# A change to a kernel

A Trainium2 kernel in raw Bass. Each change is traced through the code before it is run; then its result is given, and at the end why.

## The inputs

From the reference program:

~~~python
D_MODEL = 1024
BATCH = 1
SEQ = 512
DEPTH = 2
N_MIX_HEADS = 16
HEAD_DIM = D_MODEL // N_MIX_HEADS
N_HEADS_DIL = 6
DILATED_PAIRS = ((128, 1), (512, 4), (2048, 16))
N_HEADS_DIFF = 4
DIFF_QK_DIM = HEAD_DIM // 2
N_HEADS_SB = 6
D_MIX = (N_HEADS_DIL + N_HEADS_DIFF + N_HEADS_SB) * HEAD_DIM
IN_SIZES = (N_HEADS_DIL * HEAD_DIM,) * 3 + (N_HEADS_DIFF * 2 * DIFF_QK_DIM,) * 2 + (N_HEADS_DIFF * HEAD_DIM,) + (N_HEADS_SB * HEAD_DIM,) * 3
D_IN = sum(IN_SIZES)
D_FF = 2816
Q_BLOCK = 128
NORM_EPS = 1e-6
N_NORMS = 6
D_MIX_2 = D_MODEL
HG_WIDTH = D_MIX_2 // 2
HG_HEAD_DIM = 128
HG_HEADS = HG_WIDTH // HG_HEAD_DIM
HG_CHUNK = 64
NSA_WIDTH = D_MIX_2 - HG_WIDTH
NSA_HEAD_DIM = 64
NSA_HEADS = NSA_WIDTH // NSA_HEAD_DIM
NSA_KV_GROUPS = 2
NSA_HPG = NSA_HEADS // NSA_KV_GROUPS
CMP_BLOCK = 32
CMP_STRIDE = 16
CMP_HIDDEN = 128
SLC_BLOCK = 64
SLC_TOPK = 16
SLC_LOCAL = 2
WINDOW = 512
Q_BLOCK_2 = 64
N_BUCKETS = 32
MAX_DISTANCE = 128
ALPHA = (2.0 * DEPTH) ** 0.25
def setup_inputs(seed=0):
    out = dict(first_inputs(seed))
    for name, value in second_inputs(seed + 1).items():
        if name != "x":
            out[name + "_2"] = value
    return out
def setup_inputs(seed=0):
    import zlib
    import numpy as np
    out = dict(_drawn_inputs(seed))
    spreads = {}
    factors = {'diff_subln_gain': 3.321,
     'hg_lb_param_2': 4.544,
     'hg_norm_w_2': 8.0,
     'cmp_pos_k_2': 64.0,
     'cmp_pos_v_2': 47.011,
     'rel_bias_2': 8.0}
    for name, (base, spread) in spreads.items():
        noise = np.random.default_rng([zlib.crc32(name.encode()), seed]).standard_normal(out[name].shape)
        drawn = base * np.exp(spread * noise) if base else spread * noise
        out[name] = __import__('jax').numpy.asarray(drawn.astype(out[name].dtype))
    for name, factor in factors.items():
        out[name] = (out[name] * factor).astype(out[name].dtype)
    return out
~~~

## The kernel

This version passes the check below. Parts that the changes do not touch are left out, as marked.

~~~python
from contextlib import ExitStack
import math
import numpy as np
import concourse.bass as bass
from concourse import mybir
F32 = mybir.dt.float32
F32R = mybir.dt.float32r
BF16 = mybir.dt.bfloat16
ALU = mybir.AluOpType
ACT = mybir.ActivationFunctionType
AX_X = mybir.AxisListType.X
P = 128
S = 512
NT = S // P
# ... lines 15 to 20 left out
WIDE = KD * P
# ... lines 22 to 29 left out
DH = 64
# ... lines 31 to 34 left out
NSA = 8
# ... lines 36 to 42 left out
        self.tensor, self.width, self.at = tensor, width, 0
# ... lines 44 to 50 left out
def build(nc, t):
    ctx = ExitStack()
    with ctx:
        bank = [ctx.enter_context(nc.psum_tensor(f"bank{i}", [P, 512], F32)) for i in range(8)]
        base = -(-nc.sbuf_base // 64) * 64
        def at(name, floats, shape, dt=F32):
# ... lines 57 to 83 left out
        negR = at("negR", M + MW - 2 * P, [P, 2, P], F32R)
        acc = at("acc", M + MW, [P, S])[:, :]
        mix = at("mix", M, [P, MW])
        projT = mix[:, 0:16 * S].rearrange("p (c s) -> p c s", c=16)
        nsem = {}
        def sem(name):
            nsem[name] = ctx.enter_context(nc.semaphore(name))
            return nsem[name]
        slot_in = [sem(f"slot_in{i}") for i in range(NSLOT)]
        w_hi = sem("w_hi")
        w_lo = sem("w_lo")
        slots_done = sem("slots_done")
        xsq_ready = sem("xsq_ready")
        xsq_summed = sem("xsq_summed")
        acc_steps = sem("acc_steps")
        stat_ready = sem("stat_ready")
        g_scaled = sem("g_scaled")
        h_hi = sem("h_hi")
        gsteps = sem("gsteps")
        o_hi = sem("o_hi")
        tab_in = sem("tab_in")
        g_free = sem("g_free")
        span_in = sem("span_in")
        silu_ready = sem("silu_ready")
        sq_ready = sem("sq_ready")
        sq_used = sem("sq_used")
        ln_ready = sem("ln_ready")
        rs_ready = sem("rs_ready")
        t_ready = sem("t_ready")
        x_ready = sem("x_ready")
        h_ready = sem("h_ready")
        par_in = sem("par_in")
        par_ready = sem("par_ready")
        seq = sem("seq")
        io = sem("io")
        x_in = [sem(f"x_in{i}") for i in range(4)]
        bias_out = ctx.enter_context(nc.semaphore("bias_out"))
        r_steps = sem("r_steps")
        tp_free = sem("tp_free")
        vp_free = sem("vp_free")
        s_ready = sem("s_ready")
        p_max = sem("p_max")
        p_exp = sem("p_exp")
        p_rec = sem("p_rec")
        p_norm = sem("p_norm")
        p_second = sem("p_second")
        p_turn = sem("p_turn")
        p_back = sem("p_back")
        o_ready = sem("o_ready")
        o_taken = sem("o_taken")
        z_ready = sem("z_ready")
        z_abs = sem("z_abs")
        z_exp = sem("z_exp")
        z_ln = sem("z_ln")
        z_sp = sem("z_sp")
        z_cum = sem("z_cum")
        z_parts = sem("z_parts")
        z_w = sem("z_w")
        z_pv = sem("z_pv")
        d_sq = sem("d_sq")
        d_sum = sem("d_sum")
        d_rs = sem("d_rs")
        d_out = sem("d_out")
        y_done = sem("y_done")
        tile_done = sem("tile_done")
        early_out = sem("early_out")
        tab_first = sem("tab_first")
        tab_rest = sem("tab_rest")
        c_ready = sem("c_ready")
        x_scaled = sem("x_scaled")
        mean_out = sem("mean_out")
        mean_kept = sem("mean_kept")
        early_mid = sem("early_mid")
        shift_ready = sem("shift_ready")
        c_sq = sem("c_sq")
        c_sum = sem("c_sum")
        e_ready = sem("e_ready")
        e_sq = sem("e_sq")
        v_ready = sem("v_ready")
        var_ready = sem("var_ready")
# ... lines 164 to 176 stand in the diff
        f_dve = sem("f_dve")
        k_turn = sem("k_turn")
        k_back = sem("k_back")
        suf_ready = sem("suf_ready")
        suf_exp = sem("suf_exp")
        kd_ready = sem("kd_ready")
        lf_parts = sem("lf_parts")
        dec_ready = sem("dec_ready")
        dec_exp = sem("dec_exp")
        q_dec = sem("q_dec")
        k_dec = sem("k_dec")
        a_ready = sem("a_ready")
        a_mask = sem("a_mask")
        u_ready = sem("u_ready")
        st_ready = sem("st_ready")
        ho_ready = sem("ho_ready")
        hsq = sem("hsq")
        hsum = sem("hsum")
        hrs = sem("hrs")
        hout = sem("hout")
        hmix = sem("hmix")
        silu_g = sem("silu_g")
        gate_ready = sem("gate_ready")
        sc = Layout(work, 3072)
        sq = sc.take(2 * S).rearrange("p (b s) -> p b s", b=2)
        lnv = sc.take(S)
        rs = sc.take(S)
        tmp = sc.take(2 * S).rearrange("p (b s) -> p b s", b=2)
        gnext = small[:, 344:352]
        rlog = small[:, 340:344]
        rcol = small[:, 336:340]
        NEG1, MEAN, HEAD_MEAN, NEG_FROM, IDENT, AFTER, MASK = range(7)
        onesD, blk64, negL, ident, negones = (mats[:, i, :] for i in (MEAN, HEAD_MEAN, NEG_FROM, IDENT, NEG1))
        def slot_sem(eng, n, i=0, per=0):
            eng.wait_ge(slot_in[n % NSLOT], i * (16 * per // NSLOT) + 16 * (n // NSLOT + 1))
        def landed(eng, n, i=0, per=0):
            eng.wait_ge(w_lo, i * per + (n + 1))
        spares = set()
        ahead = set()
        by_vector = set()
        def buffer_before(n):
            n -= NSLOT
            while n in spares or n in ahead:
                n -= NSLOT
            return n
        def parts_of(n, per=0):
            if per == 0 and n in spares:
                return spareH[:, :], spareL[:, :]
            if per == 0 and n in ahead:
                return aheadH[:, :], aheadL[:, :]
            return wH[:, n % NSLOT, :], wL[:, n % NSLOT, :]
        def product(eng, out, n, c0, c1, hi, lo, first, last, per=0):
            a, b = (v[:, c0:c1] for v in parts_of(n, per))
            eng.matmul(out, a, hi, start=first, stop=False)
            eng.matmul(out, a, lo, start=False, stop=False)
            return eng.matmul(out, b, hi, start=False, stop=last)
        def load(eng, n, src, width, i=0, per=0):
            if per or n >= NSLOT:
                eng.wait_ge(w_lo, i * per + (n - NSLOT + 1))
            eng.dma_start(ring[:, n % NSLOT, 0:width], src).then_inc(slot_in[n % NSLOT], 16)
        def stream(eng, layer, arr, first, count, n0, width):
            def src(k):
                return arr[bass.ds(layer, 1), bass.ds(k, 1), :, 0:width].rearrange("a b p n -> (a b p) n")
            loops = count // NSLOT
            if loops:
                with eng.Fori(0, loops) as i:
                    for k in range(NSLOT):
                        load(eng, n0 + k, src(i * NSLOT + (first + k)), width, i, NSLOT)
            for k in range(loops * NSLOT, count):
                load(eng, n0 + k, src(first + k), width)
        def stream_down(eng, layer, arr, first, n0):
            with eng.Fori(0, KD // 2) as i:
                for k in range(6):
                    w = DOWN[k % 3] * P
                    load(eng, n0 + k, arr[bass.ds(layer, 1), bass.ds(i * 6 + (first + k), 1), :, 0:w]
                         .rearrange("a b p n -> (a b p) n"), w, i, 6)
        def hi(eng, n, width=WIDE, i=0, per=0):
            if n >= total_slots[0]:
                return
            slot_sem(eng, n, i, per)
# ... lines 257 to 261 left out
        def lo(eng, n, width=WIDE, i=0, per=0):
# ... lines 263 to 274 left out
        def los(eng, a, b):
            for n in range(a, b):
                lo(eng, n, width(n))
        def add_squares(eng, r, m, i=0, per=0):
# ... lines 279 to 291 left out
        def pe_stat_out(eng, r):
            eng.wait_ge(sq_used, 8 * r + 7 + 2)
            eng.matmul(bank[6][:, :], onesD, acc, start=True, stop=False, skip_group_check=True)
            eng.wait_ge(sq_ready, 8 * r + 8)
            eng.matmul(bank[6][:, :], onesD, sq[:, 1, :], start=False, stop=True,
                       skip_group_check=True).then_inc(stat_ready, 1)
        def pe_stat_in(eng, p, columns=False):
            eng.wait_ge(xsq_summed, p + 1)
            if columns:
                for tile in range(NT):
                    eng.matmul(bank[3][:, tile:tile + 1], acc[:, tile * P:(tile + 1) * P],
                               onesD[:, 0:1], start=True, stop=True, skip_group_check=True)
            eng.matmul(bank[6][:, :], onesD, acc, start=True, stop=True).then_inc(stat_ready, 1)
        def act_root(eng, q, eps, on=6):
# ... lines 306 to 312 left out
        def act_split(eng, xr, gains, squares, third=None):
# ... lines 314 to 347 left out
        def dve_post(eng, q, n, g, third, h0=None, gains=None, b=None):
# ... lines 349 to 358 left out
        def pair_of(eng, n, h0, banks=(0, 2)):
            landed(eng, n + 1)
            for kc in range(KD):
# ... lines 362 to 364 left out
                for out, a, b in two:
                    eng.matmul(out, a, hH[:, kc, :], start=(kc == 0), stop=False, skip_group_check=True)
                    eng.matmul(out, b, hH[:, kc, :], start=False, stop=False, skip_group_check=True)
                eng.wait_ge(h_ready, h0 + kc + 1)
                for out, a, b in two:
                    mm = eng.matmul(out, a, hL[:, kc, :], start=False, stop=(kc == KD - 1), skip_group_check=True)
                    if kc == KD - 1:
                        mm.then_inc(slots_done, 1)
        def pe_ffn(eng, c, n0, h0, free, stat=None, norm=None):
# ... lines 374 to 430 left out
        def act_y(eng, r, n1, per_tile, m, i=0, per=0):
# ... lines 432 to 434 left out
        def dve_y(eng, r, m, i=0, per=0):
# ... lines 436 to 444 left out
        def act_silu(eng, c, n0, stat=None, third=False):
# ... lines 446 to 470 left out
        def pool_silu(eng, n0):
            for k in range(0 if n0 else 1, 4):
                lo(eng, n0 + 2 + k)
            with eng.Fori(1, KF // 2) as i:
                for k in range(4):
                    lo(eng, n0 + 2 + k, WIDE, i, 4)
# ... lines 477 to 479 left out
        def act_down(eng, n1, take, within=None):
# ... lines 481 to 493 left out
        def pool_down(eng, n1):
            with eng.Fori(0, KD // 2 - 1) as i:
                for s in range(6):
                    lo(eng, n1 + s + 2, WIDE, i, 6)
            for s in range(6):
                lo(eng, n1 + 3 * (KD - 2) + s + 2, WIDE)
        def act_ffn(eng, c, r, n0, q, third=False):
# ... lines 501 to 534 left out
        def pe_proj_T(eng, n0, a, z, banks, h0=None, stat=None):
# ... lines 536 to 550 left out
        T_SCALES = ([-DH ** -0.5] * 3 + [1.0] * 3 + [-32 ** -0.5] * 2 + [1.0] * 2
                    + [DH ** -0.5] * 3 + [1.0] * 3)
# ... lines 553 to 579 left out
        def pe_proj_N(eng, n0, banks, w=512, per=(2, 2, 2, 2), taken=None):
# ... lines 581 to 596 left out
        def dve_proj_N(eng, n0, banks, dst, w=512, slots=4, scale=None):
# ... lines 598 to 631 left out
        def operands(pair, g, w):
            if pair < DIL // 2:
                return QA + pair, KA + pair, g * DH, (g + 1) * DH
            lo = g * DH + w * 32
            return QB + pair - DIL // 2, KB + pair - DIL // 2, lo, lo + 32
        LAG = 3
        def pe_soft(eng):
            eng.wait_ge(tp_free, T_FIRST)
            def scores(u):
# ... lines 641 to 643 left out
                for k in range(first_map[u], len(maps)):
# ... lines 645 to 647 left out
                    q, kk, lo, hi = operands(pair, g, w)
                    if k >= 4:
                        eng.wait_ge(p_max, k - 3)
                    eng.matmul(bank[k % 4][:, 0:(i + 1) * P], projT[lo:hi, q, i * P:(i + 1) * P],
                               projT[lo:hi, kk, 0:(i + 1) * P], start=True, stop=True).then_inc(s_ready, 1)
# ... lines 653 to 664 left out
            def pv(pair):
# ... lines 666 to 668 left out
                for j in range(NT):
                    for g in range(2):
                        h = 2 * pair + g
                        mm = eng.matmul(bank[HEADS_OUT][g * DH:(g + 1) * DH, j * P:S],
                                        V1[:, j, h * DH:(h + 1) * DH], probT[:, g, j, j * P:S],
                                        start=(j == 0), stop=(j == NT - 1), skip_group_check=True)
# ... lines 675 to 805 left out
        def z_pair(eng, pair, parts=(0, 1, 3, 2)):
# ... lines 807 to 809 left out
            for a in parts:
                c0, c1 = zcols(a, a * P, S)
                for h in heads:
                    lo = (h % 2) * DH
                    eng.matmul(zb(h, a)[:, c0:c1], projT[lo:lo + DH, KC + pair, a * P:(a + 1) * P],
                               projT[lo:lo + DH, QC + pair, a * P:S], start=(a != 3), stop=False,
                               skip_group_check=True)
                for h in heads:
                    mm = eng.matmul(zb(h, a)[:, c0:c0 + P], matsb[:, 0, :], matsb[:, 1, :],
                                    start=False, stop=True, skip_group_check=True)
                    if a == 2:
                        mm.then_inc(z_ready, 1)
        def pe_stick(eng):
            def cum(h):
                for n, b in enumerate(Z_ORDER):
                    eng.wait_ge(z_parts, 8 * h + 2 * n + 2)
                    for a in range(b + 1):
                        c0, c1 = zcols(a, b * P, S)
                        for part in (spH, spL):
                            mm = eng.matmul(zb(h, a)[:, c0:c1], negR[:, 0 if a == b else 1, :],
                                            part[:, h % 2, triangle(b):triangle(b) + (NT - b) * P],
                                            start=False, stop=True, skip_group_check=True)
                mm.then_inc(z_cum, 1)
            def pv(pair):
                eng.wait_ge(z_w, 8 * (pair + 1))
                eng.wait_ge(o_taken, 5 + pair)
                for a in range(NT):
                    for h in (2 * pair, 2 * pair + 1):
                        lo = (h % 2) * DH
                        mm = eng.matmul(bank[7][lo:lo + DH, a * P:S],
                                        V1[:, a, 640 + h * DH:640 + (h + 1) * DH],
                                        wts[:, h % 2, triangle(a):triangle(a) + (NT - a) * P],
                                        start=(a == 0), stop=(a == NT - 1), skip_group_check=True)
# ... lines 843 to 927 left out
        def pe_tile(eng, out, n0, per, m, made, parts_h, parts_l, qs=None):
# ... lines 929 to 943 left out
        def pe_early1(eng, m, qs=None):
# ... lines 945 to 1019 left out
        with nc.Block() as block:
            @block.sync
            def _(sp):
# ... lines 1023 to 1031 left out
                sp.dma_start(t["row"], rows8).then_inc(w_in1, 16)
# ... lines 1033 to 1036 left out
                sp.dma_start(spread, t["row"].unsqueeze(0).broadcast_to([P, NSA, 640])).then_inc(w_in1, 16)
# ... lines 1038 to 1082 left out
        for layer in range(DEPTH):
            with nc.Block() as block:
# ... lines 1085 to 1178 left out
                def _(pool):
# ... lines 1180 to 1184 left out
                    lo(pool, n_next + 2)
            with nc.Block() as block:
                start_layer(block)
        HQ, HGT, NQ, KCM, VCM, KSL, KWI = 0, 4, 8, 12, 13, 14, 15
# ... lines 1189 to 1207 left out
        vcmp = sc.take(128)
        valid = sc.take(1)
        sc.at = -(-sc.at // 8) * 8
# ... lines 1211 to 1215 left out
        sc.at = both_at
# ... lines 1217 to 1291 left out
        def dve_windows(eng, kind):
            if kind == 0:
                eng.wait_ge(tp_free, 2)
            for dst, j, pos_ in ((winK, KCM, posk), (winV, VCM, posv))[kind:kind + 1]:
                for g in range(2):
                    lo = g * DH
                    src = projT[lo:lo + DH, j, :].rearrange("p (n i) -> p i n", i=16)
                    for odd in range(2):
                        out = dst[odd * DH:(odd + 1) * DH, :, g * NCMP:(g + 1) * NCMP]
                        for half in range(2):
                            at_pos = pos_[lo:lo + DH, 16 * half + odd:16 * half + odd + 15:2]
                            eng.tensor_tensor(out[:, 8 * half:8 * half + 8, :],
                                              src[:, odd:odd + 15:2, half:half + NCMP],
                                              at_pos.unsqueeze(2).broadcast_to([DH, 8, NCMP]),
                                              ALU.add).then_inc(win, 1)
        def pe_compress(eng):
# ... lines 1308 to 1310 left out
            for kind, (w1, src) in enumerate(((w1k, winK), (w1v, winV))):
                for i in range(16):
                    mm = eng.matmul(bank[0][:, kind * 64:kind * 64 + 2 * NCMP], w1[:, i, :], src[:, i, :],
                                    start=(i == 0), stop=(i == 15), skip_group_check=True)
            mm.then_inc(c_hid, 1)
        def pe_compress_out(eng):
            eng.wait_ge(c_act, 1)
            for g in range(2):
                eng.matmul(bank[6][g * DH:(g + 1) * DH, 0:NCMP], w2k, chid[:, 0, g * NCMP:(g + 1) * NCMP],
                           start=True, stop=True, skip_group_check=True)
            for r in range(4):
                g = r % 2
                mm = eng.matmul(bank[7][32 * r:32 * r + NCMP, 0:DH], chid[:, 1, g * NCMP:(g + 1) * NCMP], w2v,
                                start=True, stop=True, skip_group_check=True)
# ... lines 1325 to 1330 left out
        def dve_compress(eng):
            eng.wait_ge(c_out, 1)
            eng.tensor_copy(kcmp[:, 0:NCMP], bank[6][:, 0:NCMP]).then_inc(c_done, 1)
            for r in range(4):
                rows_g = slice(32 * r, 32 * r + NCMP)
                eng.tensor_copy(vcmp[rows_g, 0:DH], bank[7][rows_g, 0:DH]).then_inc(c_done, 1)
# ... lines 1337 to 1344 left out
        def act_turn(eng, j):
            eng.wait_ge(slots_done, n_in2 + T2_SLOT[j] + 1)
            p = T2_ORDER[j]
            eng.activation(projT[:, p, :], bank[turn_bank(j)][:, :], ACT.Copy,
                           scale=-DH ** -0.5 if NQ <= p < NQ + 4 else 1.0).then_inc(tp_free, 1)
        def pe_turn(eng, j, kcs=range(KD)):
# ... lines 1351 to 1403 left out
        def pe_hgrn(eng):
# ... lines 1405 to 1418 left out
            def scores(u):
# ... lines 1420 to 1424 left out
                for l in range(LEVELS):
                    eng.matmul(bank[2 + l // 4][:, (l % 4) * P:(l % 4 + 1) * P], KL[:, u % 2, l, :],
                               QR[:, u % 2, l, :], start=True, stop=True, skip_group_check=True)
                eng.matmul(bank[3][:, 3 * P:4 * P], kT[:, h, b * P:(b + 1) * P],
                           projT[:, HQ + h, b * P:(b + 1) * P], start=True, stop=True,
                           skip_group_check=True).then_inc(a_ready, 1)
# ... lines 1431 to 1445 left out
            def output(u):
# ... lines 1447 to 1451 left out
                mm = eng.matmul(o, HV[:, b, h * P:(h + 1) * P], scs[:, u % 2, :], start=True,
                                stop=(b == 0), skip_group_check=True)
                if b:
                    n = 3 * h + b - 1
                    eng.wait_ge(st_ready, n + 1)
                    mm = eng.matmul(o, ST[:, n % 4, :], QI[:, u % 4, :], start=False, stop=True,
                                    skip_group_check=True)
# ... lines 1459 to 1574 left out
        def pool_hgrn(eng):
# ... lines 1576 to 1578 left out
                    eng.wait_ge(hout, h + 1)
                    eng.wait_ge(silu_g, 4)
                    eng.tensor_tensor(full, tmp[:, h % 2, :], full, ALU.mult).then_inc(hmix, 1)
                elif part == 1:
                    eng.wait_ge(hmix, 3 * h + 1)
                    eng.tensor_copy(guH[:, HQ + h, :], full).then_inc(hmix, 1)
                else:
                    eng.wait_ge(hmix, 3 * h + 2)
                    eng.tensor_tensor(guH[:, HGT + h, :], full, guH[:, HQ + h, :], ALU.subtract).then_inc(hmix, 1)
            eng.wait_ge(k_back, 4)
            for u in range(HU + 1):
                if late2_done(u) is not None:
                    n = n_in2 + T2_SLOT[T2_EARLY + late2_done(u)] + 2
                    lo(eng, n, width(n))
                if u >= 9 and (u - 9) % NT < 3:
                    gated((u - 9) // NT, (u - 9) % NT)
            for u in range(HU + 1, HU + 8):
                if (u - 9) % NT < 3:
                    gated((u - 9) // NT, (u - 9) % NT)
        sc.at = both_at
        pslot = [sc.take(4 * S).rearrange("p (w g s) -> p w g s", w=2, g=2) for _ in range(2)]
        pslot.append(mix[:, span_at:span_at + 4 * S].rearrange("p (w g s) -> p w g s", w=2, g=2))
        probS = sc.take(4096)
        probC = projT[:, KCM:KCM + 2, :]
        pslot_c = sc.take(4 * P).rearrange("p (r m n) -> p r m n", r=2, m=2)
        st3 = sc.take(64)
        least, sums, recip = ([st3[:, 6 * (3 * k + r):6 * (3 * k + r) + 6] for r in range(3)] for k in range(3))
        pT = [probS.rearrange("p (w j s) -> p w j s", w=2, j=NT), yflat.rearrange("p (w j s) -> p w j s", w=2, j=NT)]
        NU = 4 * NT
        CMP, SLC, WIN = range(3)
        MADE = ((CMP, 0), (SLC, 1), (CMP, 1), (SLC, 0), (WIN, 1), (WIN, 0))
        READ = ((SLC, 1), (CMP, 0), (CMP, 1), (SLC, 0), (WIN, 1), (WIN, 0))
        WRITTEN = (2, 3, 3, 4, 5, 6)
        FREED = (3, 1, 3, 4, 5, 6)
        def cw(i):
            return 8 * i + 7
        def cmp_slot(u, g):
            hp, i = divmod(u, NT)
            at = 64 * (i % 2) + 32 * g
            return pslot_c[:, hp % 2, i // 2, at:at + cw(i)]
        def score_bank(w, g, m):
            if w == CMP:
                return bank[4][:, 64 * g:64 * g + m]
            return bank[2 * (w - 1) + g][:, 0:m]
        def pe_nsa(eng):
            eng.wait_ge(tp_free, 13)
            eng.wait_ge(dec_exp, 2 * HU)
            eng.wait_ge(a_mask, A_MASKS * HU)
            eng.wait_ge(hout, HG - 1)
            def scores(u):
                hp, i = divmod(u, NT)
                n = (i + 1) * P
                if i == 0:
                    eng.wait_ge(tp_free, 13 + hp)
                for o, (w, g) in enumerate(MADE):
                    lo = g * DH
                    keys = (kcmp[lo:lo + DH, 0:cw(i)], projT[lo:lo + DH, KSL, 0:n], projT[lo:lo + DH, KWI, 0:n])[w]
                    if u:
                        eng.wait_ge(p_max, 6 * (u - 1) + FREED[o])
                    if w == CMP and g == 1:
                        eng.wait_ge(s_ready, 6 * u + 1)
                    eng.matmul(score_bank(w, g, cw(i) if w == CMP else n), projT[lo:lo + DH, NQ + hp, i * P:(i + 1) * P],
                               keys, start=True, stop=True).then_inc(s_ready, 1)
            def turn(u, w):
                i = u % NT
                for g in range(2):
                    eng.wait_ge(p_norm, 4 * u + 2 * (w - 1) + g + 1)
                    if u or w == WIN:
                        eng.wait_ge(p_back, 4 * u + 2 * (w - 2) + g + 1)
                    for j in range(i + 1):
                        mm = eng.transpose(bank[5 + g][:, j * P:(j + 1) * P], pslot[u % 3][:, w - 1, g, j * P:(j + 1) * P],
                                           ident)
                    mm.then_inc(p_turn, 1)
            def turn_cmp(hp):
                eng.wait_ge(c_norm, 4 * hp + 4)
                for m in range(2):
                    mm = eng.transpose(bank[4][:, (2 + m) * P:(3 + m) * P], pslot_c[:, hp % 2, m, :], ident)
                mm.then_inc(c_turn, 1)
            def pv(hp):
                eng.wait_ge(p_back, 16 * (hp + 1))
# ... lines 1659 to 1680 stand in the diff
            scores(1)
            pe_early2(eng, 0, (0, 1, 2))
            eng.wait_ge(hout, HG)
            for u in range(NU):
                if u + 2 < NU:
                    scores(u + 2)
                if u % NT == NT - 1:
                    turn_cmp(u // NT)
                turn(u, SLC)
                if u and u % NT == 0:
                    pv(u // NT - 1)
                if u == 0:
                    pe_early2(eng, 0, (3,))
                if u == 1:
                    eng.wait_ge(early_out, 1)
                    eng.matmul(bank[7][:, :], onesD, early2(0), start=True, stop=True).then_inc(mean_out, 1)
                if u in EARLY2_AT:
                    pe_early2(eng, EARLY2_AT.index(u) + 1)
                turn(u, WIN)
            pv(NSA // 2 - 1)
        EARLY2_AT = (2, 6, 7, 10, 11, 14, 15)
        guess = sq[:, 1, :]
        EARLY_BEFORE = [1 + sum(u < 4 * (hp + 1) for u in EARLY2_AT) for hp in range(NSA // 2)]
        A2 = B2 = 4
        A2_MADE = [(hmix, 3 * h + 3) for h in range(HG)]
        B2_MADE = [(o_taken, 1 + hp) for hp in range(NSA // 2)]
        def early2(m):
            return early[:, m, :] if m < 4 else early_more[:, m - 4, :]
        def pe_early2(eng, m, qs=None):
            if m == 1:
                eng.wait_ge(mean_kept, 1)
            elif m:
                eng.wait_ge(early_out, m)
            elif qs[0] == 0:
                eng.wait_ge(hrs, 2 * HG - 1)
            for k, hp in enumerate(range(3)):
                if m == 1 + sum(u < 4 * (hp + 1) for u in EARLY2_AT):
                    eng.wait_ge(o_taken, hp + 1)
            pe_tile(eng, bank[7][:, :], n_out2, A2, m, A2_MADE, [guH[:, HQ + h, :] for h in range(HG)],
                    [guH[:, HGT + h, :] for h in range(HG)], qs)
        def dve_early2(eng, m):
            eng.wait_ge(*tile_end(n_out2, A2, m, 0))
            eng.scalar_tensor_tensor(early2(m), xT[:, m, :], ALPHA, bank[7][:, :],
                                     ALU.mult, ALU.add).then_inc(early_out, 1)
        def dve_early2_mid(eng, m):
            if m == 1:
                eng.wait_ge(mean_kept, 1)
                eng.tensor_tensor(early2(0), early2(0), guess, ALU.subtract).then_inc(early_mid, 1)
            eng.wait_ge(early_out, m + 1)
            eng.tensor_tensor(early2(m), early2(m), guess, ALU.subtract).then_inc(early_mid, 1)
            if m < KD - 1:
                eng.wait_ge(early_mid, m + 1)
                if m > 1:
                    eng.wait_ge(acc_steps, m - 1)
                eng.tensor_tensor(acc, early2(0) if m == 1 else acc, early2(m), ALU.add).then_inc(acc_steps, 1)
        def act_guess(eng):
            eng.wait_ge(mean_out, 1)
            eng.activation(guess, bank[7][:, :], ACT.Copy, scale=float(KD)).then_inc(mean_kept, 1)
        def pe_out2(eng):
            n1 = n_out2 + A2
            h, l = ([v[:, kc, :] for kc in range(HG, KD)] for v in (hH, hL))
            first = (0, 1, 2)
            for m, qs in ((0, first), (1, first), (0, (3,)), (1, (3,))) + tuple((m, None) for m in range(2, KD)):
                if qs is None:
                    eng.wait_ge(acc_steps, KD - 2 + m - 1)
                if m == KD - 1:
                    pe_tile(eng, bank[4 + m % 2][:, :], n1, B2, m, B2_MADE, h, l, (0, 1, 2))
                    pe_within(0)[1](eng)
                    qs = (3,)
                pe_tile(eng, bank[4 + m % 2][:, :], n1, B2, m, B2_MADE, h, l, qs)
        def dve_out2(eng, m):
            if m == 0:
                eng.wait_ge(early_mid, KD)
            eng.wait_ge(*tile_end(n_out2 + A2, B2, m, KD // 2))
            eng.tensor_tensor(yT[:, m, :], bank[4 + m % 2][:, :], early2(m), ALU.add).then_inc(y_done, 1)
            if m < KD - 1:
                eng.wait_ge(acc_steps, KD - 2 + m)
                eng.tensor_tensor(acc, bank[4 + m % 2][:, :], acc, ALU.add).then_inc(acc_steps, 1)
        def dve_gates(eng):
            eng.wait_ge(gate_ready, 1)
# ... lines 1761 to 1767 left out
        def dve_nsa(eng):
# ... lines 1769 to 1772 left out
            def post(u):
# ... lines 1774 to 1783 left out
                both = pslot_c[:, hp % 2, i // 2, at:at + 64].rearrange("p (g n) -> p g n", g=2)[:, :, 0:cw(i)]
                eng.tensor_tensor(both, both, recip[r].rearrange("p (g w) -> p g w", g=2)[:, :, 0:1]
                                  .broadcast_to([P, 2, cw(i)]), ALU.mult).then_inc(c_norm, 1)
# ... lines 1787 to 1791 left out
            def back_cmp(hp):
# ... lines 1793 to 1795 left out
                eng.tensor_copy(probC[:, hp % 2, 0:2 * P], bank[4][:, 2 * P:4 * P]).then_inc(c_back, 1)
# ... lines 1797 to 1799 left out
            for u in range(NU + 2):
                if u < NU:
# ... lines 1802 to 1808 left out
                    for o, (w, g) in enumerate(READ):
                        table = tab2[:, hp + 4 * g, :] if hp else early[:, 6 + g, :]
                        m = cw(i) if w == CMP else n
# ... lines 1812 to 1836 left out
        def act_nsa(eng):
            def back(u):
                hp, i = divmod(u, NT)
                for w in range(2):
                    for g in range(2):
# ... lines 1842 to 1844 left out
                        eng.activation(pT[g][:, w, 0:i + 1, i * P:(i + 1) * P],
# ... lines 1846 to 1850 left out
            for u in range(NU + 2):
                if u < NU:
                    i, r = u % NT, u % 3
                    for o, (w, g) in enumerate(READ):
                        m = cw(i) if w == CMP else (i + 1) * P
# ... lines 1856 to 1868 left out
        def dve_sum(eng, q, n1, per_tile, m, i=0, per=0):
# ... lines 1870 to 1879 left out
        def add_output(eng, m, i=0, per=0):
# ... lines 1881 to 1887 left out
        def pe_within(q):
            def shift(eng):
                eng.wait_ge(acc_steps, OUT_SUMS + SHIFT)
                eng.matmul(bank[6][:, :], onesD, acc, start=True, stop=True,
                           skip_group_check=True).then_inc(shift_ready, 1)
            def sums(eng):
# ... lines 1894 to 1897 left out
                eng.matmul(bank[6][:, :], onesD, acc if q == 0 else yT[:, KD - 2, :], start=True, stop=False,
                           skip_group_check=True)
                eng.wait_ge(c_sum, 7 * q + 7)
                eng.matmul(bank[7][:, :], onesD, sqsum, start=True, stop=False, skip_group_check=True)
            return shift, sums
        def pe_layer_norm(eng, q):
            eng.wait_ge(y_done, 8 * q + 8 + 2)
            eng.matmul(bank[6][:, :], onesD, yT[:, KD - 1, :], start=False, stop=True,
                       skip_group_check=True).then_inc(e_ready, 1)
            eng.wait_ge(c_sq, 8 * q + 8)
            eng.matmul(bank[7][:, :], onesD, sq[:, 0, :], start=False, stop=True,
                       skip_group_check=True).then_inc(v_ready, 1)
# ... lines 1910 to 2001 left out
        for layer in range(DEPTH):
            with nc.Block() as block:
# ... lines 2004 to 2134 left out
                def _(pool):
# ... lines 2136 to 2141 left out
                    lo(pool, n_next2 + 2)
# ... lines 2143 to 2151 left out
def constants():
# ... lines 2153 to 2164 left out
    mats[2] = (j // DH == k // DH) / DH
# ... lines 2166 to 2247 left out
def laid_out_2(a, w_in_2, hg_lb_param_2, hg_norm_w_2, cmp_pos_k_2, cmp_w1_k_2, cmp_w2_k_2, cmp_pos_v_2,
# ... lines 2249 to 2256 left out
    order = [h * DH + g * 4 * DH + d for h in range(4) for g in range(2) for d in range(DH)]
    for l in range(DEPTH):
# ... lines 2259 to 2266 left out
        for kind, w in (("k", cmp_w1_k_2), ("v", cmp_w1_v_2)):
            w1[kind].append(w[l].reshape(16, 2, DH, P).transpose(1, 2, 0, 3).reshape(P, -1))
# ... lines 2269 to 2278 left out
def kernel(**inputs):
# ... lines 2280 to 2286 left out
    t["row"] = nc.dram_tensor("row", (NSA, 640), F32).ap()
# ... lines 2288 to 2292 left out
~~~

## The check

Each version is built for the chip and then run in the instruction-level simulator with its race detector on. The run must end, and the outputs must be finite and agree with the reference within bounds. A version can fail by a data race, a semaphore race, a deadlock, NaN or inf, wrong values, a read of memory that it has not written, or a refusal by the build. The simulator fills memory that was never written with NaN and refuses most reads of bytes that still belong to an earlier tile.

## Change 1, to the kernel above

~~~diff
--- before.py
+++ after.py
@@ -164,13 +164,13 @@
         sub_ready = sem("sub_ready")
         w_in1 = sem("w_in1")
         win = sem("win")
+        c_half = sem("c_half")
         c_hid = sem("c_hid")
         c_act = sem("c_act")
         c_out = sem("c_out")
         c_done = sem("c_done")
         c_norm = sem("c_norm")
         c_zero = sem("c_zero")
-        c_half = sem("c_half")
         c_turn = sem("c_turn")
         c_back = sem("c_back")
         f_act = sem("f_act")
@@ -1659,22 +1659,24 @@
                 eng.wait_ge(c_back, hp + 1)
                 eng.wait_ge(early_out, EARLY_BEFORE[hp])
                 o = bank[7]
+                blocks = o[:, :].rearrange("p (m r s) -> p m r s", m=2, r=2)
+                def compressed(r):
+                    for g in range(2):
+                        lo, row = g * DH, 64 * r + 32 * g
+                        mm = eng.matmul(blocks[lo:lo + DH, :, r, :], vcmp[row:row + cw(r + 2), 0:DH],
+                                        probC[row:row + cw(r + 2), hp % 2, 0:2 * P], start=(r == 0), stop=(r == 1),
+                                        skip_group_check=True)
+                    return mm
+                compressed(0).then_inc(c_half, 1)
                 for w in range(2):
                     for j in range(NT):
                         for g in range(2):
                             lo = g * DH
                             eng.matmul(o[lo:lo + DH, j * P:S], vg[:, j, w * P + lo:w * P + lo + DH],
-                                       pT[g][:, w, j, j * P:S], start=(w == 0 and j == 0), stop=False,
+                                       pT[g][:, w, j, j * P:S], start=False, stop=False,
                                        skip_group_check=True)
-                for i in (0, 2, 1, 3):
-                    if i == 1:
-                        mm.then_inc(c_half, 1)
-                        eng.wait_ge(c_half, hp + 1)
-                    for g in range(2):
-                        lo, row = g * DH, 64 * (i % 2) + 32 * g
-                        mm = eng.matmul(o[lo:lo + DH, i * P:(i + 1) * P], vcmp[row:row + cw(i), 0:DH],
-                                        probC[row:row + cw(i), hp % 2, i // 2 * P:(i // 2 + 1) * P], start=False,
-                                        stop=(i == NT - 1), skip_group_check=True)
+                eng.wait_ge(c_half, hp + 1)
+                mm = compressed(1)
                 mm.then_inc(o_ready, 1)
             scores(0)
             pe_hgrn_last(eng)
~~~

### Trace

1. The hunks, in order.
 - Hunk 1: `c_half = sem("c_half")` moves from after `c_zero` to before `c_hid`. The number of semaphores is unchanged.
 - Hunk 2a: in `pv(hp)`, a view `blocks` of bank 7 splits 512 columns as (m, r, s) = (2, 2, 128). A helper `compressed(r)` issues two matmuls (g = 0, 1) from `vcmp` and `probC`.
 - Hunk 2b: `compressed(0).then_inc(c_half, 1)` now comes before the `pT` products.
 - Hunk 2c: the `pT` products lose `start=(w == 0 and j == 0)` and carry `start=False`.
 - Hunk 2d: the loop over `i in (0, 2, 1, 3)` is gone. In its place stand `wait_ge(c_half, hp + 1)`, `compressed(1)` and the increment of `o_ready`.

2. Semaphore order. The name binding exists before `pe_nsa` uses it. The handles of `c_hid` to `c_zero` shift by one. The printed code addresses semaphores only by name, and `nsem` holds the same set. No printed line depends on their order.

3. Column map. Column = 256m + 128r + s, so block i = 2m + r. For r = 0 the output is columns 0:128 and 256:384 (i = 0, 2). For r = 1 it is 128:256 and 384:512 (i = 1, 3). The old operand for i was `probC[..., i // 2 * P:(i // 2 + 1) * P]`, so m = 0 reads 0:128 and m = 1 reads 128:256. The new `0:2 * P` delivers 256 columns in the same order. The out view has 2 x 128 = 256 elements per partition, and the moving operand has 256. Map closed.

4. Row range. The old reads had K = cw(i): 7, 15, 23, 31 for i = 0..3. The new K is cw(2) = 23 for r = 0 and cw(3) = 31 for r = 1. Blocks i = 2 and i = 3 are unchanged. Block i = 0 gains rows 7..22 and i = 1 gains rows 15..30 of each 32-row group. Is `vcmp` written there? `dve_compress` copies `rows_g = slice(32 * r, 32 * r + NCMP)` for r = 0..3. The old code already read rows 0..22 and 64..94 (with the g offsets) for i = 2 and 3. The new reads stay inside those rows, so stationary data is the same as before. The group index is also right: row 64r + 32g is copy 2r + g, whose parity is g.

5. Is `probC` zero in the added rows? `turn_cmp` transposes `pslot_c[:, hp % 2, m, :]`, all 128 columns, and `back_cmp` copies all 256 columns over all partitions. The added rows of m = 0 are `pslot_c` columns 7..22 (+32 for g = 1) and 79..94 (+32). `cmp_slot` places each result in `at:at + cw(i)`, and the printed normalisation touches only `0:cw(i)`. A given (i // 2, i % 2) position always belongs to the same i, so its width never varies with hp. The tail must hold something written, or the full-width transpose would already carry NaN. The line that fills it is left out; a semaphore called `c_zero` exists, and `valid`, `cmp_slot` and the normalisation show no other writer. With zero tails, each added term is 0 x finite `vcmp` = 0. The fill value itself is not printed, so this is a residual risk rather than a fault.

6. Written bits. Does starting with a partial-column matmul lose or keep stale data? `compressed(0)`, g = 0, has `start=True` and writes partitions 0..63, quadrants 0 and 1. By the Trainium skill's PSUM page, this clears the bits of the whole 2 KiB bank in those quadrants, then sets them for the columns written. g = 1 does the same for quadrants 2 and 3 and cannot clear g = 0's bits.
 Then w = 0, j = 0 covers 0:512 with `start=False`: columns 0:128 and 256:384 add to the compressed part, while 128:256 and 384:512 have clear bits and are overwritten. That drops old `early2` data. Next, j = 1 adds on 128:512, and so on to w = 1, j = 3 on 384:512. Finally `compressed(1)` has `start=False` and adds on i = 1, 3. Every column gets all three branches once.
 The passing `z_pair` uses `start=(a != 3)`, which likewise relies on a clear beyond the written columns. A stop on the last two matmuls instead of on i = 3 has no effect by that page.

7. Row tiles. Row groups at 0/32 (r = 0) and 64/96 (r = 1) are different row tiles writing the same bank and quadrants; the PSUM page names this as a collision if concurrent. The old wait stood between them directly.
 Now `compressed(0)`'s second matmul increments `c_half`. In trip hp = 0 it makes 1 and the wait asks 1; at hp = 1, 2 and 2; at hp = 3, 4 and 4. Nothing printed increments it elsewhere. The first matmul (g = 0) precedes the incrementing one; the tensor engine page states that matmuls complete in program order, so both are done.

8. What of `compressed(0)` against the `pT` products? Those have K = 128, occupying all four row groups, so they share rows 0..31 and 32..63 with the earlier small matmuls and cannot run beside them in disjoint rows. The last `pT` product likewise shares rows 64..127 with `compressed(1)`. The old order had a K = 128 product followed by row tile 0 or 32 with no wait; the relation is the same. Between g = 0 and g = 1 the output quadrants differ.

9. Inputs ready? `compressed(0)` now reads `probC` first. `eng.wait_ge(c_back, hp + 1)` stays above it, and `back_cmp` is one copy per hp. `vcmp` gets no earlier than the start of `pv(0)`, reached at u = 4 after `turn(4, SLC)`; `p_back >= 16` and `c_back >= 1` both stand before it, and compressed probabilities come from scores reading `kcmp`. The copies of `vcmp` follow `kcmp` on the Vector queue and precede `back_cmp` there, so `c_back` lies downstream of them.

10. Bank 7 free? `early_out >= EARLY_BEFORE[hp]` (2, 4, 6, 8) still stands before the first write. `mean_out`'s matmul at u = 1 is read before `mean_kept`, on which `pe_early2(1)` waits. For the other direction, `pe_early2` at m = 2, 4, 6 waits `o_taken` 1, 2, 3. `o_ready` is still on the last matmul, so output readers and slot reuse see complete sums.

11. Hang? The wait on `c_half` follows its own increment in Tensor order, with only `pT` products between and no wait among them. No cycle forms.

12. Legality. Stationary [K, 64], moving [K, 256] F32, output [64, 2 x 128] with a 256-column step inside one bank, starts at 0/32/64/96 and output partition 0/64: one bank, at most 512 columns. PSUM allows a strided output at a speed cost. A 3-D output against a 2-D moving operand has equal counts; the Trainium skill does not say that ranks must match.

13. Weighing. The riskiest new access is the read of `probC` rows 7..22 for i = 0 and 15..30 for i = 1. The full-width transpose and the fixed widths in `cmp_slot` support zeros there. The moved start is closed by the bank-wide clear, and the row-tile order by `c_half` plus the K = 128 products. No fault was found; the forecast is a pass, with the unprinted fill value and the builder's shape rule as remaining doubts.

Verdict before the run: it passes the check (chance of passing: 84 in 100).

### Result

The version passed the check. It also gave the right result on a Trainium2 chip.

## Why change 1 passed

A near version failed with a data race:

~~~text
PsumBankConflict: PSUM bank conflict (core 0): PE WRITE(bank7) and the earlier PE WRITE(bank7) both use PSUM bank 7, partitions 0-31, and nothing orders them: the earlier instruction is PE instruction #9757 and engine PE is only synchronized with PE instructions through #9749. PSUM collision: two Tensor Engine matmuls from different row tiles (stationary operands at SBUF partitions 0 and 64, tiling mode 32x64) write the same PSUM bank quadrant (partitions 0-63 and 0-63) without ordering. The PE array runs different row tiles of one tiling mode concurrently; on trn2 this is NRT error 1004 (PSUM_COLLISION) at 4 or more fp32 columns per matmul and silently wrong sums at 1-2 columns.
[cut]
~~~

From that version to this one:

~~~diff
--- before.py
+++ after.py
@@ -165,4 +165,5 @@
         w_in1 = sem("w_in1")
         win = sem("win")
+        c_half = sem("c_half")
         c_hid = sem("c_hid")
         c_act = sem("c_act")
@@ -1667,5 +1668,5 @@
                                         skip_group_check=True)
                     return mm
-                compressed(0)
+                compressed(0).then_inc(c_half, 1)
                 for w in range(2):
                     for j in range(NT):
@@ -1675,4 +1676,5 @@
                                        pT[g][:, w, j, j * P:S], start=False, stop=False,
                                        skip_group_check=True)
+                eng.wait_ge(c_half, hp + 1)
                 mm = compressed(1)
                 mm.then_inc(o_ready, 1)
~~~

The fragile place is bank 7 in `pv(hp)`. `compressed(0)` has stationary rows from partitions 0 and 32, and `compressed(1)` from 64 and 96. For each g both write the same 64 output partitions, so different row tiles of one tiling mode (the message says 32x64) write the same quadrants. The rule comes from the PSUM page and the message: software must order such writes.

`compressed(0).then_inc(c_half, 1)` and `eng.wait_ge(c_half, hp + 1)` before `compressed(1)` supply the order. The near version had neither line, and its message names a PE write against a PE write, with stationary operands at partitions 0 and 64 and output partitions 0-63. That fits the g = 0 matmuls of the two calls, #9757 likely being the one of `compressed(0)`; the hp is not printed. Sixteen K = 128 products stood between them and did not count as an order. The g = 1 pair has the same shape, but the message does not name it.

The sums stay right because the `start=True` in `compressed(0)` clears the whole bank's bits on its quadrants. For each g the first `start=False` product (w = 0, j = 0) then overwrites blocks 1 and 3 and adds on blocks 0 and 2; the later products add. The wider row ranges need zero tails in `pslot_c`, whose filling line is not printed; the correct result fits them.

The trace in hindsight. The forecast was right. Step 7 decided it: it found the row-tile hazard and counted `c_half`, 1 for 1 up to 4 for 4. Step 13 is false where it rests the row-tile order on "`c_half` plus the K = 128 products": the near version kept all 16 products and still raised the conflict, so `c_half` alone gives the order. Step 5 rested on a left-out line for the zero tails, and step 12 left open whether a 3-D output may meet a 2-D moving operand. The result settles the shape question, since the build accepted it, and supports the zero tails without showing the line. The counts in steps 3, 4, 6 and 10 recount correctly.

To carry over. When small-K matmuls into one PSUM bank are regrouped, pair every two of one tiling mode that start in different row groups and write the same quadrants, and look for a semaphore wait or an explicit drain between them. Full-height matmuls in between did not count as that order here.
